# A change to a kernel

A Trainium2 kernel in raw Bass. Each change is traced through the code before it is run; then its result is given, and at the end why.

## The inputs

From the reference program:

~~~python
D_MODEL = 1024
BATCH = 1
SEQ = 512
DEPTH = 2
N_GROUPS = 4
GROUP = D_MODEL // N_GROUPS
CHUNK = 64
HGRN_HEADS = 4
GLA_HEADS = 4
GLA_KEY = GROUP // (2 * GLA_HEADS)
GLA_GATE_RANK = 16
GLA_GATE_NORM = 16.0
RWKV_HEADS = 4
RWKV_HEAD = GROUP // RWKV_HEADS
RWKV_DECAY_RANK = 64
RWKV_A_RANK = 64
RWKV_V_RANK = 32
RWKV_GATE_RANK = 160
RWKV_LNX_EPS = 64e-5
RET_HEADS = 4
RET_KEY = GROUP // RET_HEADS
ROPE_BASE = 10000.0
HGRN_COLS = (GROUP, GROUP, GROUP, GROUP)
GLA_COLS = (GLA_HEADS * GLA_KEY, GLA_HEADS * GLA_KEY, GROUP, GLA_GATE_RANK, GROUP)
RWKV_COLS = (GROUP, GROUP, GROUP, RWKV_DECAY_RANK, RWKV_A_RANK, RWKV_GATE_RANK)
RET_COLS = (GROUP, GROUP, GROUP, GROUP)
MIXER_COLS = (sum(HGRN_COLS), sum(GLA_COLS), sum(RWKV_COLS), sum(RET_COLS))
IN_COLS = sum(MIXER_COLS)
FFN_DENSE = 2816
N_EXPERTS = 8
TOP_K = 2
FFN_EXPERT = 1408
N_DENSE = (DEPTH + 1) // 2
N_MOE = DEPTH // 2
DN_ALPHA = (2.0 * DEPTH) ** 0.25
DN_BETA = (8.0 * DEPTH) ** -0.25
DEPTH_2 = 1
def setup_inputs(seed=0):
    out = dict(first_inputs(seed))
    for name, value in second_inputs(seed + 1).items():
        if name != "x":
            out[name + "_2"] = value
    return out
def setup_inputs(seed=0):
    import zlib
    import numpy as np
    out = dict(_drawn_inputs(seed))
    spreads = {}
    factors = {'hgrn_lb_logits': 2.89,
     'hgrn_norm_g': 21.505,
     'gla_gate_b': 3.937,
     'gla_norm_g': 18.705,
     'rwkv_w2': 3.565,
     'rwkv_a0': 3.14,
     'rwkv_k_k': 8.0,
     'rwkv_k_a': 5.276,
     'rwkv_r_k': 4.347,
     'rwkv_lnx_g': 28.781,
     'rwkv_lnx_b': 8.0,
     'rwkv_v0': 61.192,
     'conv_b_2': 2.984,
     'b_rg_2': 40.306,
     'b_ig_2': 22.272,
     'sinks_2': 4.179,
     'ffn2_post_g_2': 3.734,
     'rwkv_v1': 8.0,
     'rwkv_v2': 8.0}
    for name, (base, spread) in spreads.items():
        noise = np.random.default_rng([zlib.crc32(name.encode()), seed]).standard_normal(out[name].shape)
        drawn = base * np.exp(spread * noise) if base else spread * noise
        out[name] = jnp.asarray(drawn.astype(out[name].dtype))
    for name, factor in factors.items():
        out[name] = (out[name] * factor).astype(out[name].dtype)
    return out
~~~

## The kernel

This version passes the check below. Parts that the changes do not touch are left out, as marked.

~~~python
import numpy as np
import concourse.bass as bass
from concourse import mybir
F32 = mybir.dt.float32
I32 = mybir.dt.int32
U32 = mybir.dt.uint32
ACT = mybir.ActivationFunctionType
ALU = mybir.AluOpType
AX = mybir.AxisListType
P = 128
SEQ = 512
D = 1024
TT = SEQ // P
DT = D // P
# ... lines 15 to 28 left out
HQ, HF, GQ, GK, RR, RK, RV, RWA, RG, RQ, RKK = 0, 2, 4, 5, 6, 8, 10, 12, 13, 15, 17
LOW = RG + 1
GLR_ROW = 32
two_tiles = lambda tile: [("F", tile, 0, 128), ("F", tile + 1, 128, 128)]
IN_PIECES = [[(1808, 256)], [(2064, 256)], [(2320, 256)], [(2576, 256)], [(2832, 32), (1536, 96)],
             [(0, 256)], [(256, 256)], [(1024, 256)], [(2864, 256)], [(3120, 256)],
             [(512, 512, 0)], [(512, 512, 4)], [(1280, 256, 0), (1552, 256, 0)], [(1280, 256, 4), (1552, 256, 4)], [(3376, 512, 0)], [(3376, 512, 4)]]
IN_UNITS = [two_tiles(RR), two_tiles(RK), two_tiles(RV), two_tiles(RWA), [("F", LOW, 0, 128)],
# ... lines 37 to 39 left out
PRAW, PSPL = 2, 3
# ... lines 41 to 48 left out
TOKW = 1536
# ... lines 50 to 60 left out
HT0 = TOK0 + TT * TOKW
# ... lines 62 to 114 left out
CF = {}
for _name, _n in (("ident", 128), ("headcol", 8), ("invf", 1), ("iota8", 8), ("token", TT)):
    CF[_name] = (sum(n for _, n in CF.values()), _n)
NCF = sum(n for _, n in CF.values())
# ... lines 119 to 129 left out
IN_RING = 2
# ... lines 131 to 138 left out
    def up(self, n=1, times=1):
        self.sent += n * times
        return self.sem, n
    def at(self, n):
        return self.sem, self.base + n
# ... lines 144 to 158 left out
    def sig(self, name):
        return self.k.sig(f"{self.name}_{name}")
class Early:
    def __init__(self, k, load, loaded, n, raw, split):
        self.k, self.nc, self.load, self.loaded, self.n, self.raw, self.split = k, k.nc, load, loaded, n, raw, split
    def sp_load(self):
        self.load(self.nc.sync)
    def act_round(self):
        nc = self.nc
        nc.scalar.wait_ge(*self.loaded.at(self.n))
        nc.scalar.activation(self.split[:, 0], self.raw, ACT.Copy).then_inc(*self.k.sig("early_rounded_part").up())
    def dve_rest(self, here=False):
        nc = self.nc
        if here:
            nc.vector.wait_ge(*self.k.sig("early_rounded_part").at(1))
        nc.vector.tensor_tensor(self.split[:, 1], self.raw, self.split[:, 0].bitcast(F32), ALU.subtract).then_inc(*self.k.sig("early_rest").up())
class HeadStart:
# ... lines 176 to 196 stand in the diff
    def norm(self, O, SQ, gate, out, eps, small, center=False, gain=None, add=None):
        self.O, self.SQ, self.gate, self.out, self.eps, self.gain, self.add, self.center = O, SQ, gate, out, eps, gain, add, center
        SM, N = self.k.SM, TT * NHEAD
# ... lines 200 to 207 left out
    def dve_centre(self):
# ... lines 209 to 212 left out
        nc.vector.tensor_tensor(self.o3, self.o3, self.per_head(self.mean), ALU.subtract).then_inc(*self.centred.up())
# ... lines 214 to 240 left out
class Linear(HeadNorm):
# ... lines 242 to 248 left out
        self.S = k.area(G_S, 2048)
        self.Z = [k.area(o, GROUP) for o in Z]
        self.turned, self.kt_ready, self.out_mm, self.o_ready, self.z_mm, self.z_ready, self.gate_ready = (self.sig(n) for n in (
            "keys_and_diagonal_products", "keys_and_diagonal_ready", "output_products", "outputs_ready", "state_products", "state_ready", "output_gate_ready"))
    def out_at(self, c):
        return self.k.bank(2 + c % 2, GROUP)
    def pe_turn(self):
        nc, PS = self.nc, self.k.PS
        self.keys_done(nc.tensor)
        for c in range(TT - 1):
            for j in range(self.T):
                o = G_PS + (c * self.T + j) * P
                mm = nc.tensor.transpose(PS[:, o:o + P], self.K[:, j * SEQ + c * P:j * SEQ + (c + 1) * P], self.k.cf("ident"))
        mm.then_inc(*self.turned.up())
# ... lines 263 to 320 left out
        self.l, self.q, self.K, self.D, self.op, self.before = l, q, key, D, op, before
# ... lines 322 to 333 left out
    def at(self, l):
        return G_PS + (l % 2) * 1024
# ... lines 336 to 401 left out
        block = self.D[l].rearrange("p (m u) -> p m u", u=2)
# ... lines 403 to 426 left out
        S = self.S.rearrange("p (n i) -> p n i", i=P)
# ... lines 428 to 452 left out
class Hgrn(Decay):
    def __init__(self, k, l, before):
# ... lines 455 to 458 left out
        at = [G_D + 1024 - (2048 >> i) for i in range(1, LEVELS)]
        D = [f] + [k.area(at[i], 512 >> i) for i in range(LEVELS - 1)] + [dec]
# ... lines 461 to 505 left out
class Gla(Decay):
    def __init__(self, k, l, before):
        super().__init__(k, "gla")
        at = [G_D + 1024 - (1024 >> i) for i in range(LEVELS + 1)]
        D = [k.area(at[i], 512 >> i) for i in range(LEVELS + 1)]
# ... lines 511 to 516 left out
        self.loaded, self.gate_mm, self.biased, self.softplus, self.gate_open = (self.sig(n) for n in (
            "w2_loaded", "gate_product", "gate_biased", "softplus_done", "gate_open"))
    def sp_load(self):
        self.nc.sync.dma_start(self.w2, self.k.ap["gla_gate_w2"][self.l]).then_inc(*self.loaded.up(16))
# ... lines 521 to 556 left out
class Retention(Linear):
# ... lines 558 to 567 left out
        self.loaded, self.swapped, self.cosines, self.rotated, self.mms, self.kd_ready, self.s_ready = (self.sig(n) for n in (
            "tables_loaded", "rotary_swapped", "cosine_parts_ready", "rotary_ready", "score_products", "decayed_keys_ready", "scores_ready"))
# ... lines 570 to 572 left out
    def sp_load(self):
        sp, k = self.nc.sync, self.k
        sp.dma_start(self.sn, k.rotary[0]).then_inc(*self.loaded.up(16))
        sp.dma_start(self.cs, k.rotary[1]).then_inc(*self.loaded.up(16))
        sp.dma_start(self.tab, k.ap["ret_c"]).then_inc(*self.loaded.up(16))
# ... lines 578 to 635 left out
class RwkvFront(Part):
# ... lines 637 to 655 left out
    def bank(self, b, n=HALF):
        return self.k.PS[:, R_PS + b * HALF:R_PS + b * HALF + n]
# ... lines 658 to 663 left out
    def beside(self, eng, p):
        nc, l = self.nc, self.l
        if (eng is nc.scalar or eng is nc.vector) and p in (4, 5) or eng is nc.tensor and p == 6:
# ... lines 667 to 714 left out
    def sp_load(self):
        sp, ap, l, n = self.nc.sync, self.k.ap, self.l, self.loaded
        sp.dma_start(self.w2a2[0:64, :], ap["rwkv_w2"][l]).then_inc(*n.up(16))
        sp.dma_start(self.w2a2[64:128, :], ap["rwkv_a2"][l]).then_inc(*n.up(16))
        if l > 0:
            sp.dma_start(self.v1, ap["rwkv_v1"][l - 1].rearrange("(a p) n -> p a n", p=P)).then_inc(*n.up(16))
            sp.dma_start(self.v2, ap["rwkv_v2"][l - 1]).then_inc(*n.up(16))
# ... lines 722 to 798 left out
                mm = nc.tensor.transpose(self.bank(2 + j)[:, c * P:(c + 1) * P], heads, self.k.cf("ident"))
# ... lines 800 to 867 left out
class Rwkv(HeadNorm):
# ... lines 869 to 879 left out
        self.tokens = [k.area(R_TOK + 1024 * i, TT, GROUP) for i in range(4)]
# ... lines 881 to 896 left out
    def bank(self, b, n=HALF):
        return self.k.PS[:, R_PS + b * HALF:R_PS + b * HALF + n]
# ... lines 899 to 905 left out
        sp, ap, l, n = self.nc.sync, self.k.ap, self.l, self.g2_loaded
# ... lines 907 to 919 left out
        a, b, _, _ = self.pairs[i]
# ... lines 921 to 932 left out
        _, _, out, m = self.pairs[i]
# ... lines 934 to 938 left out
    def pe_turn(self, i):
        nc = self.nc
        if i > 0:
            nc.tensor.wait_ge(*self.copied.at(i))
        for c in range(TT):
            for j in range(2):
                o = R_PS + 2 * HALF + c * GROUP + j * P
                mm = nc.tensor.transpose(self.k.PS[:, o:o + P], self.turns[i][:, j * SEQ + c * P:j * SEQ + (c + 1) * P], self.k.cf("ident"))
        mm.then_inc(*self.turned.up())
# ... lines 948 to 983 left out
                mm = nc.tensor.transpose(self.bank(h)[:, c * P:(c + 1) * P], self.U[:, h, c, :], self.k.cf("ident"))
# ... lines 985 to 1069 left out
        _, BT, KT, VT = self.tokens
# ... lines 1071 to 1137 left out
class Lru(Part):
# ... lines 1139 to 1156 left out
    def sp_load(self):
        sp = self.nc.sync
        sp.wait_ge(*self.zeroed.at(2))
        for w, name in ((self.Wr, "w_rg_2"), (self.Wi, "w_ig_2")):
            src = self.k.ap[name][0].rearrange("(j b) i o -> b i j o", b=2)
            for b in range(2):
                a = slice(b * HD, (b + 1) * HD)
                sp.dma_start(w[a, :, a], src[b]).then_inc(*self.loaded.up(16))
# ... lines 1165 to 1290 left out
class Attention(Part):
# ... lines 1292 to 1297 left out
        self.S = [k.area(14336 + 1024 * i, HG, 256) for i in range(2)]
# ... lines 1299 to 1302 left out
        (self.loaded, self.mms, self.p_in, self.p_out, self.turned, self.pt_ready, self.o_mm, self.o_ready, self.sq, self.var_ready, self.root, self.y_mm, self.hi, self.lo) = (
            self.sig(n) for n in (
                "tables_loaded", "score_products", "softmax_ready", "softmax_exped", "probabilities_turned", "probabilities_ready", "output_products", "outputs_ready",
                "squares_summed", "variance_ready", "root_ready", "outputs_turned", "outputs_hi_ready", "outputs_lo_ready"))
# ... lines 1307 to 1314 left out
    def sp_load(self):
        sp, ap = self.nc.sync, self.k.ap
        sp.dma_start(self.MA, ap["window"]).then_inc(*self.loaded.up(16))
        sp.dma_start(self.snk, ap["rows"][13, 0:QH].partition_broadcast(P)).then_inc(*self.loaded.up(16))
# ... lines 1319 to 1327 left out
    def pe_turn(self, u):
        nc = self.nc
        nc.tensor.wait_ge(*self.p_out.at(2 * u + 1))
        if u > 0:
            nc.tensor.wait_ge(*self.pt_ready.at(u))
        for h in range(self.HG):
            for b in range(self.w0(u) // P, 2):
                o = 6 * HALF + (2 * h + b) * P
                mm = nc.tensor.transpose(self.k.PS[:, o:o + P], self.S[u % 2][:, self.slot(h), b * P:(b + 1) * P], self.k.cf("ident"))
        mm.then_inc(*self.turned.up())
# ... lines 1338 to 1409 left out
                mm = nc.tensor.transpose(self.k.bank(4 + j)[:, t * P:(t + 1) * P], self.O[:, t, j * P:(j + 1) * P], self.k.cf("ident"))
# ... lines 1411 to 1432 left out
class RowTail(Part):
    behind = 1
    def __init__(self, k, rows, early=None, start=None):
        super().__init__(k, "tail")
        self.rows, self.early, self.start = rows, early, start
        self.gain, self.second = k.area(TAIL_ROW, D), k.area(TAIL_RAW, D)
# ... lines 1439 to 1441 left out
        self.hi, self.lo, self.done, self.added, self.normed, self.turned, self.parts, self.moved = (self.sig(n) for n in (
            "slices_hi_ready", "slices_lo_ready", "row_tile_products", "second_half_added", "rows_normed", "turned_to_feature", "feature_tile_split", "feature_tile_copied"))
# ... lines 1444 to 1454 left out
    def sp_second(self):
        sp = self.nc.sync
        sp.wait_ge(*self.hi.at(2))
        sp.wait_ge(*self.lo.at(2))
        sp.dma_start(self.second, self.rows[1].partition_broadcast(P)).then_inc(*self.second_in.up(16))
# ... lines 1460 to 1463 left out
    def dve_slice(self, j):
        dve = self.nc.vector
        dve.wait_ge(*self.hi.at(j + 1))
        dve.tensor_tensor(self.k.TSPL[:, j, 1, :], self.raw[:, j, :], self.k.TSPL[:, j, 0, :].bitcast(F32), ALU.subtract).then_inc(*self.lo.up())
# ... lines 1468 to 1479 left out
    def pe_turn(self, t):
        nc, KH = self.nc, DT // 2
        if t == 0:
            self.banks_free(nc.tensor)
        if t >= 2:
            nc.tensor.wait_ge(*self.moved.at(2 * (t - 1)))
        for b in range(2):
            nc.tensor.wait_ge(*self.normed.at(2 * t + b + 1))
            for k in range(KH):
# ... lines 1489 to 1498 stand in the diff
            nc.scalar.wait_ge(*self.turned.at(2 * t + b + 1))
            nc.scalar.activation(self.x(0, t, b), self.turn_bank(t, b).rearrange("p (k n) -> p k n", n=P), ACT.Copy).then_inc(*self.parts.up())
    def dve_rests(self, t):
        nc = self.nc
        for b in range(2):
            nc.vector.wait_ge(*self.parts.at(2 * t + b + 1))
            nc.vector.tensor_tensor(self.x(1, t, b), self.turn_bank(t, b).rearrange("p (k n) -> p k n", n=P), self.x(0, t, b).bitcast(F32), ALU.subtract).then_inc(*self.moved.up())
class LayerTail(RowTail):
    def __init__(self, k, rows, early, start=None):
# ... lines 1508 to 1512 left out
    def bank_free(self):
        return self.added.at(2)
# ... lines 1515 to 1517 left out
    def dve_tile(self, t):
        nc, s, H = self.nc, self.dve, self.k.H
# ... lines 1520 to 1524 left out
        nc.vector.tensor_tensor(y, y, self.k.bank(t), ALU.add).then_inc(*self.added.up())
        nc.vector.wait_ge(*self.added.at(t + 1))
# ... lines 1527 to 1535 left out
        if t > 0:
            self.dve_rests(t - 1)
    def dve_end(self):
        self.dve_rests(TT - 1)
# ... lines 1540 to 1548 left out
class RootTail(RowTail):
    behind = 2
    def __init__(self, k, rows, factor, early=None, junk=TAIL_RAW + 4 * HALF, start=None):
        super().__init__(k, rows, early, start)
        small = lambda i: k.area(TAIL_SMALL + TT * i, TT)
        self.first_sum, self.second_sum, self.r, self.new_first, self.new_second, self.r2 = (small(i) for i in range(6))
        self.scale, self.pre = 1.0 / (D * factor * factor), len(rows) > 1
        self.junk = [k.area(junk + i * HALF, HALF) for i in range(3)]
        self.first_sq, self.second_sq, self.var, self.root, self.added_up, self.new_sq, self.new_var, self.new_root, self.stored = (self.sig(n) for n in (
# ... lines 1558 to 1563 stand in the diff
        return x[:, t:t + 1]
    def half(self, x, b):
        return x[:, b * HALF:(b + 1) * HALF]
    def act_first(self, t):
# ... lines 1568 to 1577 left out
    def act_tile(self, t):
        nc, k = self.nc, self.k
        nc.scalar.wait_ge(*self.added.at(t + 1))
# ... lines 1581 to 1606 left out
    def dve_add(self, t):
        nc, y = self.nc, self.half(self.k.H[:, t, :], 1)
        nc.vector.wait_ge(*self.done.at(t + 1))
        nc.vector.tensor_tensor(y, y, self.k.bank(t), ALU.add).then_inc(*self.added.up())
# ... lines 1611 to 1618 left out
    def dve_pre_norm(self, t):
# ... lines 1620 to 1624 left out
        for b in range(2):
            nc.vector.scalar_tensor_tensor(self.half(self.k.H[:, t, :], b), self.half(self.k.X2[:, t, :], b), self.col(self.r2, t), self.half(self.second, b),
                                           ALU.mult, ALU.mult).then_inc(*self.normed.up())
    def dve_tile(self, t):
        nc, s, k = self.nc, self.dve, self.k
        y, bank, r = k.H[:, t, :], self.scratch(t), self.col(self.r, t)
        self.dve_add(t)
        if t > 0 and self.pre:
            self.dve_new_variance(t - 1)
        nc.vector.wait_ge(*self.added.at(t + 1))
# ... lines 1635 to 1637 left out
        if t > 0 and self.pre:
            self.dve_new_factor(t - 1)
        nc.vector.wait_ge(*self.root.at(t + 1))
        s.link(nc.vector.reciprocal(r, r))
# ... lines 1642 to 1650 stand in the diff
            last = TT - 1
            self.dve_new_variance(last)
            self.dve_new_factor(last)
            self.dve_pre_norm(last)
            for t in range(TT - 2, TT):
                self.dve_rests(t)
    def sp_store(self):
        sp = self.nc.sync
        for t in range(TT):
            for b in (range(2) if t == TT - 1 else (slice(0, 2),)):
                n = b + 1 if t == TT - 1 else 2
                cols = slice(b * HALF, (b + 1) * HALF) if t == TT - 1 else slice(0, D)
# ... lines 1663 to 1665 left out
class OutTail(RootTail):
    def __init__(self, k, rows, rl, ra, early, start):
        super().__init__(k, rows, 1.0, early, junk=SECOND_ROW + D, start=start)
        self.second, self.rl, self.ra = k.area(SECOND_ROW, D), rl, ra
# ... lines 1670 to 1672 left out
    def bank_free(self):
        return self.added.at(TT)
# ... lines 1675 to 1680 left out
    def sp_second(self):
        self.nc.sync.dma_start(self.second, self.rows[1].partition_broadcast(P)).then_inc(*self.second_in.up(16))
# ... lines 1683 to 1692 left out
    def dve_add(self, t):
# ... lines 1694 to 1696 left out
        nc.vector.scalar_tensor_tensor(y, self.other_bank(t), self.col(self.ra, t), y, ALU.mult, ALU.add).then_inc(*self.added.up())
class MixOut(Part):
    def __init__(self, k, w, row_g, row_b, mixers, early=None, ahead=None, router=None, start=None):
        super().__init__(k, "out")
        self.w, self.rows, self.early, self.ahead, self.router, self.start = w, (row_g, row_b), early, ahead, router, start
        self.R, self.L, self.H, self.E = self.mixers = mixers
# ... lines 1703 to 1708 left out
        self.loaded = [k.sig(f"w_piece_loaded{r}") for r in range(PRAW)]
        (self.hi, self.lo, self.turned, self.parts, self.moved, self.products, self.added, self.rows_in, self.var, self.root, self.normed) = (self.sig(n) for n in (
            "w_piece_hi_ready", "w_piece_lo_ready", "outputs_then_tiles_turned", "outputs_then_tiles_rounded", "outputs_then_tiles_split",
            "column_half_products", "column_half_added", "rows_loaded", "variance_ready", "root_ready", "rows_normed"))
        if router is not None:
            self.routed, self.router_in = k.sig("router_products"), k.sig("moe_router_loaded")
    GROUPS = (0, 3, 2, 1)
    last = TT - 1
    OWN = DT
    def split(self, m):
        return self.moved.at(2 * self.GROUPS.index(m) + 2)
    def group_bank(self, m, b):
        return self.k.bank((4 if m in (1, 2) else 6) + b)
    def sp_first_pieces(self):
        sp, k = self.nc.sync, self.k
# ... lines 1724 to 1728 left out
        sp, k = self.nc.sync, self.k
# ... lines 1730 to 1752 left out
                mm = nc.tensor.transpose(self.group_bank(m, b)[:, t * P:(t + 1) * P], self.Y[:, t, (2 * m + b) * P:(2 * m + b + 1) * P], self.k.cf("ident"))
# ... lines 1754 to 1761 left out
    def dve_group(self, m):
        nc, XR, n = self.nc, self.k.XR, 2 * self.GROUPS.index(m)
# ... lines 1764 to 1793 left out
    def pe_first_half(self):
# ... lines 1795 to 1805 left out
        nc.tensor.wait_ge(*self.split(3))
        for t in range(TT):
            self.pe_group_products(3, t)
        nc.tensor.wait_ge(*self.split(2))
# ... lines 1810 to 1813 left out
        nc.tensor.wait_ge(*self.split(1))
        for t in range(TT):
            self.pe_group_products(1, t).then_inc(*self.products.up())
    def pe_turn(self, t):
        nc, KH = self.nc, DT // 2
        if t == 0:
            nc.tensor.wait_ge(*self.added.at(TT))
        elif t >= 2:
            nc.tensor.wait_ge(*self.moved.at(self.OWN + 2 * (t - 1)))
        for b in range(2):
            nc.tensor.wait_ge(*self.normed.at(2 * t + b + 1))
            for k in range(KH):
                mm = nc.tensor.transpose(self.turn_bank(t, b)[:, k * P:(k + 1) * P], self.k.H[:, t, (b * KH + k) * P:(b * KH + k + 1) * P], self.k.cf("ident"))
            mm.then_inc(*self.turned.up())
    def turn_bank(self, t, b):
        return self.k.bank(2 * (t % 2) + b)
    def pe_route(self, t):
# ... lines 1831 to 1833 left out
        nc.tensor.wait_ge(*self.moved.at(self.OWN + 2 * t + 2))
# ... lines 1835 to 1837 left out
    def pe_second_half(self):
        router, last = self.router, self.last
        for t in range(TT):
# ... lines 1841 to 1845 left out
                    self.pe_route(t - 2)
            mm.then_inc(*self.products.up())
            if t > 0:
                self.pe_turn(t - 1)
# ... lines 1850 to 1857 stand in the diff
        nc, k, KH, rs = self.nc, self.k, DT // 2, self.rs
        for p in range(2, 4):
            self.act_piece(p)
        if self.early is not None:
            nc.scalar.wait_ge(*self.products.at(TT))
            self.early.act_round()
        for t in range(TT):
            nc.scalar.wait_ge(*self.var.at(t + 1))
            nc.scalar.activation(rs[:, t:t + 1], rs[:, t:t + 1], ACT.Sqrt).then_inc(*self.root.up())
            for b in range(2):
                bank = self.turn_bank(t, b).rearrange("p (k n) -> p k n", n=P)
                nc.scalar.wait_ge(*self.turned.at(self.OWN + 2 * t + b + 1))
                if self.router is None:
                    nc.scalar.activation(k.XR[:, 0, b * KH:(b + 1) * KH, t * P:(t + 1) * P], bank, ACT.Copy).then_inc(*self.parts.up())
                else:
                    nc.scalar.activation(k.HT[:, b * KH:(b + 1) * KH, t * P:(t + 1) * P], bank, ACT.Copy).then_inc(*self.moved.up())
    def dve_tile_rests(self, t):
        nc, k, KH = self.nc, self.k, DT // 2
        for b in range(2):
            nc.vector.wait_ge(*self.parts.at(self.OWN + 2 * t + b + 1))
            x = [k.XR[:, i, b * KH:(b + 1) * KH, t * P:(t + 1) * P] for i in range(2)]
            nc.vector.tensor_tensor(x[1], self.turn_bank(t, b).rearrange("p (k n) -> p k n", n=P), x[0].bitcast(F32), ALU.subtract).then_inc(*self.moved.up())
    def dve_first_half(self):
# ... lines 1881 to 1883 left out
        for t in range(TT):
            y = k.H[:, t, 0:HALF]
            nc.vector.wait_ge(*self.products.at(t + 1))
            nc.vector.scalar_tensor_tensor(y, y, ALPHA, k.bank(t), ALU.mult, ALU.add).then_inc(*self.added.up())
        for t in range(TT):
            nc.vector.wait_ge(*self.added.at(t + 1))
# ... lines 1890 to 1892 left out
    def dve_second_half(self):
        nc, k, s = self.nc, self.k, self.dve
        H, st, mv, rs = k.H, self.st, self.mv, self.rs
        nc.vector.wait_ge(*self.rows_in.at(32))
        for t in range(TT):
            y = H[:, t, HALF:D]
            nc.vector.wait_ge(*self.products.at(TT + t + 1))
            nc.vector.scalar_tensor_tensor(y, y, ALPHA, k.bank(4 + t), ALU.mult, ALU.add).then_inc(*self.added.up())
            nc.vector.wait_ge(*self.added.at(TT + t + 1))
# ... lines 1902 to 1918 left out
class Kernel:
    def __init__(self, nc, ap):
        self.nc, self.ap, self.counts, self.spare, self.made = nc, ap, {}, {}, 0
        self.rotary = nc.dram_tensor("rotary", (2, P, SEQ), F32, kind="Internal").ap()
        self.tokens = nc.dram_tensor("tokens", (SEQ, D), F32, kind="Internal").ap()
# ... lines 1924 to 1964 left out
    def sig(self, name):
        if name not in self.counts:
            if name not in self.spare and (self.made < MOST_SIGNALS or name.startswith(LASTING)):
                self.spare[name], self.made = Signal(self.nc, f"{name}_{self.made}"), self.made + 1
            self.counts[name] = self.spare.pop(name if name in self.spare else next(iter(self.spare)))
        return self.counts[name]
# ... lines 1971 to 1978 left out
    def cf(self, name):
        a, n = CF[name]
        return self.CF[:, a:a + n]
# ... lines 1982 to 1984 left out
    def bank(self, b, n=HALF):
        return self.PS[:, b * HALF:b * HALF + n]
    def first_units(self, gate, up, kind="ffn", n=2):
        def ahead(sp):
            for r in range(n):
                for u, w in enumerate((gate, up)):
                    sp.dma_start(self.GRAW[:, r, u * D:(u + 1) * D].rearrange("p (k f) -> p k f", k=DT),
                                 w[:, r * P:(r + 1) * P].rearrange("(k p) f -> p k f", p=P)).then_inc(*self.sig(f"{kind}_gate_up_loaded{r}").up(16))
# ... lines 1993 to 2002 left out
    def piece_start(self):
        return HeadStart(self, (0, 1), lambda u, s, d: self.WEARLY[:, s, d * PW + u * P:d * PW + (u + 1) * P])
    def early_piece(self, w, pieces):
        n = DT * sum(c for _, c in pieces[0])
        early = Early(self, lambda sp: self.load_piece(sp, w, pieces, EARLY_RAW, 0), self.sig("w_piece_loaded0"), 16 * len(pieces[0]),
                      self.area(EARLY_RAW, DT * PW)[:, 0:n], self.WEARLY[:, :, 0:n])
        early.second = lambda sp: self.load_piece(sp, w, pieces, HT0, 1)
        return early
    def stage_ffn(self, passes, gate_w, up_w, down_w, factor, make_tail, start=None):
        nc, H, XR, HID, TMP = self.nc, self.H, self.XR, self.HID, self.TMP
# ... lines 2013 to 2034 left out
        with nc.Block() as block:
# ... lines 2036 to 2175 left out
            def _(dve):
# ... lines 2177 to 2201 left out
                for i in range(passes):
                    for f in range(FU):
# ... lines 2204 to 2210 left out
                        nc.vector.tensor_tensor(HID[:, 1, f, :], TMP[:, f % 2, :], HID[:, 0, f, :].bitcast(F32), ALU.subtract).then_inc(*hid_lo.up())
# ... lines 2212 to 2231 left out
                if early is not None:
                    early.dve_rest(here=True)
# ... lines 2234 to 2243 left out
            a = a.rearrange("p (a b c) -> p a b c", b=dims[1], c=dims[2])
        return a
    def ft(self, i, n=1):
# ... lines 2247 to 2268 stand in the diff
        self.close()
    def stage_to_feature(self, src, dst, scale=None, split=None, ahead=None, early=None):
        nc, PS = self.nc, self.PS
        turned, moved, parts = self.sig("turned_to_feature"), self.sig("feature_tile_copied"), self.sig("feature_tile_split")
        ident = self.cf("ident")
        with nc.Block() as block:
            @block.sync
            def _(sp):
                if ahead is not None:
                    ahead(sp)
            @block.tensor
            def _(pe):
                for k in range(DT):
                    for t in range(TT):
                        mm = nc.tensor.transpose(PS[:, k * HALF + t * P:k * HALF + (t + 1) * P], src[:, t, k * P:(k + 1) * P], ident)
                    mm.then_inc(*turned.up())
            @block.scalar
            def _(act):
                for k in range(DT):
                    act.wait_ge(*turned.at(k + 1))
                    if split is not None:
                        nc.scalar.activation(split[:, 0, k, :], self.bank(k), ACT.Copy, scale=1.0 if scale is None else scale(k)).then_inc(*parts.up())
                    elif k % 2 == 0:
                        nc.scalar.activation(dst[:, k, :], self.bank(k), ACT.Copy, scale=1.0 if scale is None else scale(k)).then_inc(*moved.up())
            @block.vector
            def _(dve):
                if early is not None:
                    early.dve_rest()
                for k in range(DT):
                    if split is not None:
                        dve.wait_ge(*parts.at(k + 1))
                        nc.vector.scalar_tensor_tensor(split[:, 1, k, :], self.bank(k), 1.0 if scale is None else scale(k), split[:, 0, k, :].bitcast(F32),
                                                       ALU.mult, ALU.subtract).then_inc(*moved.up())
                    elif k % 2 == 1:
                        dve.wait_ge(*turned.at(k + 1))
                        if scale is None:
                            nc.vector.tensor_copy(dst[:, k, :], self.bank(k)).then_inc(*moved.up())
                        else:
                            nc.vector.tensor_scalar(dst[:, k, :], self.bank(k), scale(k), None, ALU.mult).then_inc(*moved.up())
# ... lines 2308 to 2314 left out
    def first_pieces(self, w, pieces, raw_at):
        return lambda sp: [self.load_piece(sp, w, pieces, raw_at, p) for p in range(PRAW)]
    def stage_stream(self, w, pieces, units, raw_at, copy_out, engines=2, row=None, shift=None, beside=None, ring=PSPL, banks=8, early=0, start=None):
        nc, XR = self.nc, self.XR
# ... lines 2319 to 2333 left out
        turn = lambda j: turns[j]
# ... lines 2335 to 2347 left out
        with nc.Block() as block:
# ... lines 2349 to 2362 left out
            def _(pe):
                for i, (p, u, t) in enumerate(flat):
# ... lines 2365 to 2376 left out
                    for k in range(0 if start is not None and p == 0 else nk):
                        if kind == "F":
                            out = self.bank(j % banks)[0:n, :]
                            trio = [(ws[0][:, k, :], XR[:, 0, k, :]), (ws[0][:, k, :], XR[:, 1, k, :]), (ws[1][:, k, :], XR[:, 0, k, :])]
                        else:
                            out = self.bank(j % banks, n)
                            xs = [XR[:, s, k0 + k, t * P:(t + 1) * P] for s in range(2)]
                            trio = [(xs[0], ws[0][:, k, :]), (xs[0], ws[1][:, k, :]), (xs[1], ws[0][:, k, :])]
# ... lines 2385 to 2394 left out
            def _(act):
                j = 0
                for p in range(len(pieces) + 1):
                    if early <= p < len(pieces):
                        act.wait_ge(*loaded[p % PRAW].at(dmas(p)))
                        if p >= ring:
                            act.wait_ge(*used.at(p - ring + 1))
                        nc.scalar.activation(place(p)[:, 0, 0:size[p]], raw[:, p % PRAW, 0:size[p]], ACT.Copy).then_inc(*hi.up())
                    while j < len(sums) and sums[j][0] < p:
                        if shifted[j]:
                            act.wait_ge(*done.at(j + 1))
                            out, _, own = shift(sums[j][1])
                            nc.scalar.activation(out, self.bank(j % banks), ACT.Copy, scale=own).then_inc(*scaled.up())
                        elif turn(j) == 0:
                            act.wait_ge(*done.at(j + 1))
                            copy_out(0, sums[j][1], sums[j][2], j).then_inc(*copied[0].up())
# ... lines 2411 to 2414 left out
            def _(dve):
                j = 0
                for p in range(len(pieces) + 1):
                    if early <= p < len(pieces):
                        split_waits(dve, p, hi)
                        nc.vector.tensor_tensor(place(p)[:, 1, 0:size[p]], raw[:, p % PRAW, 0:size[p]],
                                                place(p)[:, 0, 0:size[p]].bitcast(F32), ALU.subtract).then_inc(*lo.up())
                    while j < len(sums) and sums[j][0] < p:
                        if shifted[j]:
                            dve.wait_ge(*scaled.at(sum(shifted[:j + 1])))
                            out, before, _ = shift(sums[j][1])
                            nc.vector.scalar_tensor_tensor(out[:, 1:SEQ], self.bank(j % banks)[:, 0:SEQ - 1], before, out[:, 1:SEQ], ALU.mult, ALU.add).then_inc(*copied[1].up())
                        elif turn(j) == 1:
                            dve.wait_ge(*done.at(j + 1))
                            copy_out(1, sums[j][1], sums[j][2], j).then_inc(*copied[1].up())
                        j += 1
                    if beside is not None:
                        beside(dve, p)
            @block.gpsimd
            def _(pool):
                if beside is not None:
                    beside(pool, None)
        self.close()
    def project(self, w, pieces, units, row, ft, tok, l=None, beside=None, start=None):
        nc = self.nc
        banks = 8 if l is None else 4
        def copy_out(engine, u, t, j):
            kind, where, _, n = u
            b = j % banks
            out, src = (ft(where)[0:n, :], self.bank(b)[0:n, :]) if kind == "F" else (tok(where, n)[:, t, :], self.bank(b, n))
            return nc.vector.tensor_copy(out, src) if engine else nc.scalar.activation(out, src, ACT.Copy)
        def shift(u):
            i = u[1] - RR
# ... lines 2448 to 2454 stand in the diff
        pos = n1.bitcast(I32)
        loaded, step, angles, trig, stored = (self.sig(n) for n in ("positions_loaded", "dve_steps", "angles_ready", "sines_ready", "rotary_stored"))
        MAGIC = 12582912.0
# ... lines 2458 to 2460 left out
        def turn(dve, turn):
            s = Steps(dve, step)
            s.link(nc.vector.tensor_scalar(n1, ang, 1.0 / (2.0 * np.pi), turn, ALU.mult, ALU.add))
            s.link(nc.vector.tensor_scalar(n1, n1, MAGIC, None, ALU.add))
            s.link(nc.vector.tensor_scalar(n1, n1, MAGIC, None, ALU.subtract))
# ... lines 2466 to 2468 left out
            s.link(nc.vector.tensor_scalar(x, x, turn * 2.0 * np.pi, None, ALU.add))
            nc.vector.tensor_scalar(x, x, LIM, -LIM, ALU.min, ALU.max).then_inc(*angles.up())
        def beside(eng, p):
# ... lines 2472 to 2496 left out
    def row(self, i):
# ... lines 2498 to 2507 left out
            def _(sp):
                E.sp_load()
                L.sp_load()
                R.sp_gate_weights()
                sp.wait_ge(*R.g2_loaded.at(32))
                sp.wait_ge(*E.loaded.at(48))
                O.sp_first_pieces()
                O.sp_later()
# ... lines 2516 to 2787 left out
            def _(sp):
                sp.dma_start(G, row_g.partition_broadcast(P)).then_inc(*loaded.up(16))
                sp.dma_start(Bb, row_b.partition_broadcast(P)).then_inc(*loaded.up(16))
                if early is not None or ahead is not None:
                    sp.wait_ge(*loaded.at(32))
                if early is not None:
                    early.sp_load()
                if ahead is not None:
                    ahead(sp)
# ... lines 2797 to 2815 left out
            def _(act):
                act.wait_ge(*var_ready.at(1))
                nc.scalar.activation(rs, rs, ACT.Sqrt).then_inc(*root_ready.up())
                if early is not None:
                    early.act_round()
        self.close()
    def stage_router(self):
# ... lines 2823 to 2828 left out
        with nc.Block() as block:
            @block.sync
            def _(sp):
                sp.dma_start(self.tokens.rearrange("(t p) d -> p t d", p=P), self.H).then_inc(*rows.up(16))
                sp.wait_ge(*rows.at(16))
            @block.vector
            def _(dve):
# ... lines 2836 to 2838 left out
                nc.vector.tensor_tensor(lg, lg, bc(mx), ALU.subtract).then_inc(*centred.up())
# ... lines 2840 to 2852 left out
                iota = self.cf("iota8").unsqueeze(1).broadcast_to([P, TT, 8])
                for i, h in enumerate((hot, hot2)):
# ... lines 2855 to 2858 left out
            @block.scalar
            def _(act):
                act.wait_ge(*centred.at(1))
                nc.scalar.activation(pr, lg, ACT.Exp).then_inc(*exped.up())
# ... lines 2863 to 2870 stand in the diff
            def beside(eng, p):
# ... lines 2872 to 2878 stand in the diff
                dw = ap["ffn_w_down"][0].rearrange("(e f) d -> e f d", f=FPASS)
                early = self.early_unit(gw[0], uw[0])
                self.stage_mixers(l, ap["w_out"][l], rows[0], rows[1], early=early, start=self.unit_start((4, 5)))
                piece = self.early_piece(ap["w_in"][1], IN_PIECES)
                self.stage_ffn(2, lambda i: gw[i], lambda i: uw[i], lambda i: dw[i], ALPHA, lambda k: LayerTail(k, [rows[2], rows[3]], piece, self.piece_start()), self.unit_start((4, 5)))
            else:
                gwm, uwm, dwm = ap["moe_w_gate"][0], ap["moe_w_up"][0], ap["moe_w_down"][0]
                self.stage_mixers(l, ap["w_out"][l], rows[5], rows[6], ahead=self.first_units(gwm[0], uwm[0], "moe", FRING), router=ap["moe_router"][0])
                self.stage_router()
                self.stage_slots()
                self.stage_moe(lambda i, ahead=0: gwm[ahead:][i], lambda i, ahead=0: uwm[ahead:][i], lambda i: dwm[i])
# ... lines 2890 to 2902 left out
            def _(sp):
                sp.dma_start(self.IOTA, self.ap["slot_iota"].partition_broadcast(P)).then_inc(*iota_in.up(16))
                sp.wait_ge(*cleared.at(2))
                for i, x in enumerate(self.expert_rows):
                    sp.dma_start(x.rearrange("(e s) d -> e s d", s=ROWS_EACH)[:, ZERO_ROW, :], self.area(YMAIN0, 2, HALF)[0:N_EXPERTS, i, :]).then_inc(*stored[i].up(16))
                sp.wait_ge(*iota_in.at(16))
            @block.gpsimd
            def _(pool):
                pool.memset(self.area(YMAIN0, 2, HALF)[0:N_EXPERTS], 0.0).then_inc(*cleared.up())
                pool.memset(self.area(XR0 + D, D), 0.0).then_inc(*cleared.up())
            @block.scalar
            def _(act):
                for n in ("gate_up_hi_ready", "down_hi_ready", "silu_done", "hidden_hi_ready", "tokens_hi_ready", "main_rows_out", "tail_rests_moved"):
                    act.sem_inc(*self.sig("moe_" + n).up(8))
# ... lines 2917 to 2941 left out
            def _(pe):
                for n in ("gate_up_products", "down_products", "gathered"):
                    pe.sem_inc(*self.sig("moe_" + n).up(8))
                pe.wait_ge(*ready.at(1))
                flat = lambda x: x.rearrange("p t e -> p (t e)")
                nc.tensor.matmul(self.bank(0, 32), tri, flat(sel), start=True, stop=False)
                nc.tensor.matmul(self.bank(0, 32), ones, flat(selc), start=False, stop=True)
                nc.tensor.matmul(self.bank(1, 8), ones, tot, start=True, stop=True).then_inc(*mms.up())
        self.close()
    def stage_moe(self, gate_w, up_w, down_w):
# ... lines 2952 to 2992 left out
        with nc.Block() as block:
# ... lines 2994 to 3027 left out
            def _(pe):
                def gather():
                    ident = self.cf("ident")
# ... lines 3031 to 3104 left out
            def _(pool):
# ... lines 3106 to 3109 left out
                def find_places():
# ... lines 3111 to 3113 left out
                    split = lambda x: x.rearrange("p (i t) e -> p i t e", i=2)
# ... lines 3115 to 3332 left out
            def _(sp):
                sp.dma_start(self.PAR[:, 0:64], ap["par2"]).then_inc(*loaded.up(16))
                sp.wait_ge(*loaded.at(16))
            @block.vector
            def _(dve):
                nc.vector.tensor_copy(self.X2, self.H).then_inc(*copied.up())
# ... lines 3339 to 3366 left out
            def _(act):
                for t in range(TT):
                    nc.scalar.activation(H[:, t, :], X2[:, t, :], ACT.Square, accum_out=ss[:, t:t + 1]).then_inc(*sums.up())
                act.wait_ge(*var_ready.at(1))
                nc.scalar.activation(ss, ss, ACT.Sqrt).then_inc(*root_ready.up())
                act.wait_ge(*factor_ready.at(1))
                for t in (1, 3):
                    nc.scalar.activation(H[:, t, :], X2[:, t, :], ACT.Copy, scale=ss[:, t:t + 1]).then_inc(*normed.up())
            @block.vector
            def _(dve):
                s = Steps(dve, step)
                self.norm_factor(dve, s, ss, sums, var_ready, root_ready, 1)
                dve.sem_inc(*factor_ready.up())
                for t in (0, 2):
                    s(nc.vector.tensor_scalar(H[:, t, :], X2[:, t, :], ss[:, t:t + 1], None, ALU.mult))
# ... lines 3382 to 3389 left out
            def _(sp):
                A.sp_load()
                R.sp_load()
                sp.wait_ge(*R.conv.at(3))
                sp.wait_ge(*R.pool_conv.at(1))
                self.load_piece(sp, w, OUT_PIECES, FT0, 0)
                sp.wait_ge(*R.gated.at(1))
                self.load_piece(sp, w, OUT_PIECES, FT0, 1)
            @block.gpsimd
            def _(pool):
                R.pool_zero()
                R.pool_convolve(3)
                R.pool_inputs()
                R.pool_decay_squares()
# ... lines 3404 to 3478 left out
    def stage_out_two(self, w, rows, rl, ra, early, start):
        nc, XR, W = self.nc, self.XR, self.WOUT
# ... lines 3481 to 3485 left out
        with nc.Block() as block:
# ... lines 3487 to 3499 left out
            def _(pe):
                def products(p, t, out):
                    ws = [W[p % 3][:, s, :].rearrange("p (k c) -> p k c", k=KH) for s in range(2)]
                    for k in range(KH):
                        xs = [XR[:, s, (p % 2) * KH + k, t * P:(t + 1) * P] for s in range(2)]
                        for q, (a, b) in enumerate(((xs[0], ws[0]), (xs[0], ws[1]), (xs[1], ws[0]))):
                            mm = nc.tensor.matmul(out, a, b[:, k, :], start=k == 0 and q == 0, stop=k == KH - 1 and q == 2)
                    return mm
# ... lines 3508 to 3565 left out
    def block_two(self):
# ... lines 3567 to 3571 left out
        parts = self.gate_up_parts
# ... lines 3573 to 3585 left out
def shape_constants():
    ar = np.arange(P)
    j, i = ar[:, None], ar[None, :]
    cf = np.zeros((P, NCF), np.float32)
# ... lines 3590 to 3669 left out
~~~

## The check

Each version is built for the chip and then run in the instruction-level simulator with its race detector on. The run must end, and the outputs must be finite and agree with the reference within bounds. A version can fail by a data race, a semaphore race, a deadlock, NaN or inf, wrong values, a read of memory that it has not written, or a refusal by the build. The simulator fills memory that was never written with NaN and refuses most reads of bytes that still belong to an earlier tile. The race detector takes semaphore waits and drains, with what follows from them, as order. Queue order serves between TensorE's matmuls and transposes, except in the row-tile case below; on another engine it does not order a compute instruction's write after an earlier compute instruction's read, whatever the distance. It also counts as data races, when nothing orders them, two engines on one PSUM bank and 32-partition quadrant, reads included; two matmuls from different row tiles of one tiling mode into one bank and quadrant; and two Pool instructions in which different Q7 cores both read or both write the same 16 partitions, the cores being counted from each operand's start partition. A wait on an engine's compute instruction covers its earlier compute instructions. Most reads of SBUF or PSUM bytes last written under another tensor's name are refused, padding included.

## Change 1, to the kernel above

~~~diff
--- before.py
+++ after.py
@@ -176,21 +176,20 @@
     def __init__(self, k, banks, weights):
         self.k, self.nc, self.banks, self.weights = k, k.nc, banks, weights
         self.flip = int(banks[0] == 2)
-    def products(self, u, tokens, out=None):
-        k, out = self.k, self.k.bank(self.banks[u]) if out is None else out
-        for d in range(DT):
-            trio = ((0, 0), (0, 1), (1, 0))
-            for q, (i, j) in enumerate(trio):
+    def products(self, u, tokens, ds=range(DT)):
+        k, out = self.k, self.k.bank(self.banks[u])
+        for d in ds:
+            for q, (i, j) in enumerate(((0, 0), (0, 1), (1, 0))):
                 mm = self.nc.tensor.matmul(out[:, tokens], self.weights(u, i, d), k.XR[:, j, d, tokens], start=d == 0 and q == 0, stop=d == DT - 1 and q == 2)
         return mm
-    def pe_first_tokens(self, split, free):
+    def pe_ready(self, split, free):
         pe = self.nc.tensor
         pe.wait_ge(*self.k.sig("early_rounded_part").at(1))
         pe.wait_ge(*self.k.sig("early_rest").at(1))
         pe.wait_ge(*split)
         pe.wait_ge(*free)
-        for u in range(2):
-            self.products(u, slice(0, SEQ // 2))
+    def pe_first_tokens(self, u, ds=range(DT)):
+        self.products(u, slice(0, SEQ // 2), ds)
     def pe_last_tokens(self, u):
         return self.products(u, slice(SEQ // 2, SEQ))
 class HeadNorm(Part):
@@ -1489,10 +1488,13 @@
                 mm = nc.tensor.transpose(self.turn_bank(t, b)[:, k * P:(k + 1) * P], self.k.H[:, t, (b * KH + k) * P:(b * KH + k + 1) * P], self.k.cf("ident"))
             mm.then_inc(*self.turned.up())
     def pe_end(self):
-        for t in range(TT - self.behind, TT):
-            if t == TT - 1 and self.start is not None:
-                self.start.pe_first_tokens(self.moved.at(4), self.bank_free())
-            self.pe_turn(t)
+        start = self.start
+        self.pe_turn(TT - 2)
+        start.pe_ready(self.moved.at(4), self.bank_free())
+        start.pe_first_tokens(0)
+        start.pe_first_tokens(1, range(0, DT // 2))
+        self.pe_turn(TT - 1)
+        start.pe_first_tokens(1, range(DT // 2, DT))
     def act_turned(self, t):
         nc = self.nc
         for b in range(2):
@@ -1558,6 +1560,13 @@
             "first_half_squares", "second_half_squares", "variance_ready", "root_ready", "residual_added", "new_squares", "new_variance_ready", "new_root_ready", "output_stored"))
     def banks_free(self, pe):
         pe.wait_ge(*self.first_sq.at(TT))
+    def pe_end(self):
+        start = self.start
+        start.pe_ready(self.moved.at(4), self.bank_free())
+        start.pe_first_tokens(0)
+        self.pe_turn(TT - 2)
+        self.pe_turn(TT - 1)
+        start.pe_first_tokens(1)
     def bank_free(self):
         return self.added_up.at(4)
     def col(self, x, t):
@@ -1642,9 +1651,11 @@
         for b, part in enumerate((self.half(y, 0), bank)):
             x = self.half(k.X2[:, t, :], b)
             nc.vector.scalar_tensor_tensor(x, part, r, x, ALU.mult, ALU.add).then_inc(*self.added_up.up())
+        if t == TT - 1 and self.pre:
+            self.dve_rests(t - 2)
         if t > 0 and self.pre:
             self.dve_pre_norm(t - 1)
-        if t > 1 and self.pre:
+        if 1 < t < TT - 1 and self.pre:
             self.dve_rests(t - 2)
     def dve_end(self):
         if self.pre:
@@ -1850,8 +1861,12 @@
         if router is not None:
             self.pe_route(last - 1)
         if self.start is not None:
-            self.start.pe_first_tokens(self.moved.at(self.OWN + 4), self.added.at(TT + 2))
+            self.start.pe_ready(self.moved.at(self.OWN + 4), self.added.at(TT + 2))
+            self.start.pe_first_tokens(0)
+            self.start.pe_first_tokens(1, range(0, DT // 2))
         self.pe_turn(last)
+        if self.start is not None:
+            self.start.pe_first_tokens(1, range(DT // 2, DT))
         if router is not None:
             self.pe_route(last)
     def act_second_half(self):
@@ -2247,22 +2262,57 @@
         return self.A[:, FT0 + i * SEQ:FT0 + (i + n) * SEQ]
     def tok(self, col, n=GROUP):
         return self.area(TOK0, TT, TOKW)[:, :, col:col + n]
-    def stage_load(self, ahead):
-        nc, ap = self.nc, self.ap
-        loaded = self.sig("inputs_loaded")
+    def stage_begin(self, early, start):
+        nc, ap, XR, H = self.nc, self.ap, self.XR, self.H
+        rows_in = [self.sig(f"x_rows_loaded{t}") for t in range(TT)]
+        const_in, loaded, turned, parts, moved = (self.sig(n) for n in ("identity_loaded", "inputs_loaded", "turned_to_feature", "feature_tile_split", "feature_tile_copied"))
+        bank = lambda t, b: self.bank(2 * t + b)
+        part = lambda i, t, b: XR[:, i, b * (DT // 2):(b + 1) * (DT // 2), t * P:(t + 1) * P]
+        tile = lambda t, b: bank(t, b).rearrange("p (k n) -> p k n", n=P)
         with nc.Block() as block:
             @block.sync
             def _(sp):
-                sp.dma_start(self.H, ap["x"][0].rearrange("(t p) d -> p t d", p=P)).then_inc(*loaded.up(16))
-                sp.dma_start(self.CF[:, :], ap["const_f"]).then_inc(*loaded.up(16))
+                sp.dma_start(self.CF[:, :], ap["const_f"]).then_inc(*const_in.up(16))
+                early.sp_load()
+                for t in range(TT):
+                    sp.dma_start(H[:, t, :], ap["x"][0, t * P:(t + 1) * P, :]).then_inc(*rows_in[t].up(16))
+                early.second(sp)
                 sp.dma_start(self.PAR[:, 0:2 * NPAR], ap["par"]).then_inc(*loaded.up(16))
                 sp.dma_start(self.MASK, ap["const_i"]).then_inc(*loaded.up(16))
                 sp.dma_start(self.B[:, NCI * P + 1024:NCI * P + 1536], ap["const_g"]).then_inc(*loaded.up(16))
-                ahead(sp)
-                sp.wait_ge(*loaded.at(80))
+                sp.wait_ge(*loaded.at(48))
+            @block.tensor
+            def _(pe):
+                def turn(t):
+                    pe.wait_ge(*rows_in[t].at(16))
+                    for b in range(2):
+                        for k in range(DT // 2):
+                            d = b * (DT // 2) + k
+                            mm = nc.tensor.transpose(bank(t, b)[:, k * P:(k + 1) * P], H[:, t, d * P:(d + 1) * P], self.cf("ident"))
+                        mm.then_inc(*turned.up())
+                pe.wait_ge(*const_in.at(16))
+                turn(0)
+                turn(1)
+                turn(2)
+                start.pe_ready(moved.at(4), moved.at(2))
+                start.pe_first_tokens(0)
+                turn(3)
+                start.pe_first_tokens(1)
+            @block.scalar
+            def _(act):
+                early.act_round()
+                for t in range(TT):
+                    for b in range(2):
+                        act.wait_ge(*turned.at(2 * t + b + 1))
+                        nc.scalar.activation(part(0, t, b), tile(t, b), ACT.Copy).then_inc(*parts.up())
             @block.vector
             def _(dve):
-                dve.wait_ge(*loaded.at(80))
+                early.dve_rest(here=True)
+                for t in range(TT):
+                    for b in range(2):
+                        dve.wait_ge(*parts.at(2 * t + b + 1))
+                        nc.vector.tensor_tensor(part(1, t, b), tile(t, b), part(0, t, b).bitcast(F32), ALU.subtract).then_inc(*moved.up())
+                dve.wait_ge(*loaded.at(48))
                 for l in range(2):
                     a = PAR["mu"][0] + l * NPAR
                     nc.vector.tensor_scalar(self.SM[:, OWN_MU + 9 * l:OWN_MU + 9 * l + 9], self.PAR[:, a:a + 9], -1.0, 1.0, ALU.mult, ALU.add).then_inc(*self.sig("dve_steps").up())
@@ -2448,7 +2498,7 @@
             if l is None or u[0] != "F" or not 0 <= i < 9:
                 return None
             return ft(u[1]), self.par(l, "mu", i), self.SM[:, OWN_MU + 9 * l + i:OWN_MU + 9 * l + i + 1]
-        self.stage_stream(w, pieces, units, HT0, copy_out, row=row, shift=shift, beside=beside, ring=PSPL if l is None else IN_RING, banks=banks, early=0 if l == 0 else 1, start=start)
+        self.stage_stream(w, pieces, units, HT0, copy_out, row=row, shift=shift, beside=beside, ring=PSPL if l is None else IN_RING, banks=banks, early=1, start=start)
     def rotary_beside(self):
         nc, ap = self.nc, self.ap
         ang, n1, x = (self.area(ROT0 + SEQ * i, SEQ) for i in range(3))
@@ -2863,8 +2913,7 @@
         self.close()
     def block_one(self):
         ap = self.ap
-        self.stage_load(self.first_pieces(ap["w_in"][0], IN_PIECES, HT0))
-        self.stage_to_feature(self.H, None, split=self.XR)
+        self.stage_begin(self.early_piece(ap["w_in"][0], IN_PIECES), self.piece_start())
         for l in range(2):
             rows = ap["rows"]
             front, rotary = RwkvFront(self, l), self.rotary_beside() if l == 0 else None
@@ -2872,7 +2921,7 @@
                 front.beside(eng, p)
                 if rotary is not None:
                     rotary(eng, p)
-            self.project(ap["w_in"][l], IN_PIECES, IN_UNITS, rows[l * 5 + 4], self.ft, self.tok, l=l, beside=beside, start=self.piece_start() if l > 0 else None)
+            self.project(ap["w_in"][l], IN_PIECES, IN_UNITS, rows[l * 5 + 4], self.ft, self.tok, l=l, beside=beside, start=self.piece_start())
             if l == 0:
                 split = lambda w: w.rearrange("d (e f) -> e d f", f=FPASS)
                 gw, uw = split(ap["ffn_w_gate"][0]), split(ap["ffn_w_up"][0])
~~~

### Trace

1. The hunks, in order.
 - HeadStart: `products` takes a range `ds`. The waits move to `pe_ready`, and `pe_first_tokens(u, ds)` now issues one unit.
 - RowTail `pe_end`: the loop over `range(TT - self.behind, TT)` becomes a fixed list of `pe_turn(TT - 2)`, ready, products, `pe_turn(TT - 1)`, products. It touches the turn banks, `turned`, and the start banks.
 - RootTail: gets its own `pe_end`, with unit 0 before both turns and unit 1 after them. In `dve_tile(3)`, `dve_rests(1)` moves before `dve_pre_norm(2)`.
 - MixOut: unit 1 is split around `pe_turn(last)`.
 - `stage_load` plus one `stage_to_feature` become `stage_begin`, with all eight banks, XR, H, five named signals and four row signals.
 - `project` uses `early=1` for every layer. `block_one` gives layer 0 a piece start.

2. HeadStart. Flags are `start=d == 0 and q == 0` and `stop=d == DT - 1 and q == 2`. With `ds` 0..3 then 4..7, start is true only at d=0 and stop only at d=7. Does a transpose between the halves disturb the open group? In MixOut, `turn_bank(3, b)` is bank 2 or 3, while `unit_start((4, 5))` uses banks 4 and 5. The Trainium skill's PSUM page states that `first_mm` clears bits only in the bank written, so the group in bank 5 continues by adding. The split is sound.

3. MixOut waits. `pe_ready(self.moved.at(self.OWN + 4), self.added.at(TT + 2))` is the same pair as before. `added` at 6 means banks 4 and 5 have been read by the vector engine for t=0 and 1. XR tokens 0..255 are complete at `moved` 12. These two values close the bank and operand questions.

4. `stage_begin`, first trips. Turn(0) waits `rows_in[0]` 16 and `const_in` 16, and writes banks 0 and 1. The scalar engine waits `turned` 1 and 2, and the vector engine waits `parts` 1 and 2, so readers of one bank are in sequence. Tile 3 uses banks 6 and 7, so no bank is reused by turns. Before unit 0 writes bank 0, PE waits `moved` 4, hence banks 0..3 have been read and both XR parts of tokens 0..255 are written. Unit 1 writes bank 1 under the same wait. No race here.

5. `stage_begin`, early piece. PE waits `early_rounded_part` 1 and `early_rest` 1. The scalar engine issues `early.act_round()` first, and the vector engine issues `early.dve_rest(here=True)` first. Neither depends on a turn, so there is no cycle. The load is issued by SP after `const_f`. Whether EARLY_RAW or HT0 overlaps H or CF lies in left-out lines. The vector engine's later wait, `loaded.at(48)`, matches three DMAs of 16.

6. RootTail. Does unit 0 wait for something that needs turn(2)? `moved` 4 comes from `dve_rests(1)`, now before `dve_pre_norm(2)` in tile 3. Its input is turn(1), which belongs to the main loop because `behind = 2` left 2 and 3 to the end. The old code had turn(2) first and hence waited for pre-norm of tile 2. The new wait still follows tile 3's `added_up` increments on the vector engine. The place of `act_round` relative to `act_turned(2)` is left out, so that possible cycle cannot be decided.

7. RowTail `pe_end` for LayerTail. Which tiles does the unchanged loop turn? `RowTail` has `behind = 1`, and `class LayerTail(RowTail)` shows no class attribute before its `__init__`. The old end ran `range(TT - 1, TT)`, tile 3 alone. Each tile had to be turned for the passing version: `dve_tile(3)` runs `self.dve_rests(2)`, which waits `parts` 6, which needs `turned` 6. So tiles 0, 1 and 2 were turned before `pe_end`, giving `turned` = 6. The loop itself is left out, but the diff has no hunk on it or on `behind`.

8. Run the new end with that. `pe_turn(TT - 2)` is `pe_turn(2)` a second time. It waits `moved` 2 (tile 0) and `normed` 5 and 6, all already required by the first turn(2). It then writes `turn_bank(2, 0)` and `turn_bank(2, 1)` again and raises `turned` to 7 and 8.

9. Is there a wait for the readers of the first turn(2)? The readers are `act_turned(2)` after `turned` 5 and 6, and `dve_rests(2)` after `parts` 5 and 6. They signal `parts` 6 and `moved` 6. PE waits neither before the second transposes. TensorE queue order orders only its own two writes, so the bank is written while the scalar or vector engine may be reading it. That is an unordered access on one bank and quadrant, and the Trainium skill's PSUM page calls such an overlap a collision even where the data are equal.

10. Further consequence. For tile 3 the scalar engine waits `turned` 7 and 8, which the duplicate supplies. It can then copy `turn_bank(3, b)` before the real turn(3), which raises 9 and 10. `pe_turn(3)` waits `moved` 4 and its own `normed`, neither of which holds it behind the scalar engine's premature read. That is a second race on tile 3's turn bank, with tile 1's old contents going into XR.

11. Could the extra turn instead hang? Its waits are satisfiable and the counts only rise early, so no wait lacks an increment. All `turned` increments come from PE in order, so the semaphore has no competing writer.

12. `project` with `early=1`, l=0: piece 0 is not split in the stream, and `range(0 if start is not None and p == 0 else nk)` shows that the start's products replace it. The signal for piece 1 comes from `early.second`. This is consistent with layer 1's old use.

13. Weighing. The duplicate turn in LayerTail, reached through `stage_ffn` of layer 0, is unordered on every schedule against the scalar and vector reads of tile 2. The premature read of tile 3 comes after it, and wrong values would come later still. The remaining doubt is the unprinted loop and LayerTail's unprinted lines, which might hold another `behind` or an override. The forecast is a data race on a turn bank.

Verdict before the run: it fails with a data race (chance of passing: 15 in 100).

### Result

The version failed with a data race.

~~~text
PsumBankConflict: PSUM bank conflict (core 0): Activation READ(psum) and the earlier PE WRITE(psum) both use PSUM bank 4, partitions 0-31, and nothing orders them: the earlier instruction is PE instruction #3501 and engine Activation is only synchronized with PE instructions through #3493.
Prior Instruction I-5530 :  PE Matmult out=[dt.float32@psum_set+2432:[[4096, 128], [1, 128]]] in=[dt.float32@const_sb_51_set:[[149, 128], [1, 128]], dt.float32@h_tok_49_set+2432:[[4096, 128], [1, 128]]] start_tensor_calc=True stop_tensor_calc=True is_transpose=True tile_size=(128, 128) tile_position=(0, 0)  update:S[hgrn_state_ready_70]++1
Current Instruction I-5919 : ACT Activation wait:S[hgrn_state_ready_70]>=8 out=[dt.float32r@x_split_55_set+256:[[8192, 128], [512, 4], [1, 128]]] in=[dt.float32@psum_set+2048:[[4096, 128], [1, 512]], 0, 1, 0] func=ActivationFunctionType.Copy  update:S[hgrn_output_gate_ready_71]++1
~~~

## Trying a fix

Steps 7 to 9 found this. PE #3501 is the k=3 transpose of tile 2 into bank 4 in the repeated `pe_turn(TT - 2)`. The activation is ordered only through #3493, eight transposes earlier, likely the first turn's. The repair must turn tile 2 once, so the added call goes.

~~~diff
--- before.py
+++ after.py
@@ -1490,5 +1490,4 @@
     def pe_end(self):
         start = self.start
-        self.pe_turn(TT - 2)
         start.pe_ready(self.moved.at(4), self.bank_free())
         start.pe_first_tokens(0)
~~~

With one turn of tile 2, `turned` again reaches 6 before `pe_end` and 8 after it, so tile 3's readers count its own transposes. `moved` 4 comes from tile 1, so `pe_ready` needs no removed turn. The start's products keep their split around tile 3. The main doubt is `RootTail.pe_end`, which this run may not have reached: unit 0 now waits for the early piece before turn 2, and the place of its rounding is unprinted. Chance of passing: 82 in 100.

The patched version passed the check.

The pass confirms that the added turn was the fault. Without it, the copies of tile 3 wait for their own transposes. The patch cures the fault and gives up nothing of the change: unit 1 stays split around tile 3. The try's "likely the first turn's" rests on the left-out loop. The pass also answers the forecast's doubt about `RootTail.pe_end`, though no run tested that hunk alone, and the patched version was not run on a chip.

## Why change 1 failed

The deciding rule comes from the check, and the Trainium skill's PSUM page has it too: two engines on one bank and quadrant need an order. Before the change, `range(TT - self.behind, TT)` tied the end to what the main loop had left, so each tile was turned once and `turned`, with `parts` after it for the vector engine, ordered its readers behind the writes.

A chip is exposed too (not run): that page says a TensorE write overlapping a ScalarE read raises `PSUM_COLLISION`, and colliding reads mostly return wrong data.

The trace in hindsight. The forecast before the run was right. Step 7 decided it, by taking `behind = 1` and inferring that tiles 0, 1 and 2 were already turned; steps 8 and 9 gave the duplicate and the missing wait for the readers.

Step 7 rested on the left-out loop and the unprinted lines of `LayerTail`; the message and the repair bear it out. Step 10's second fault, tile 3 released by counts 7 and 8, goes with the removed call, though its "tile 1's old contents" rested on the unprinted `turn_bank`. The patched version's run also clears, for the check, the overlap doubt of step 5 and the cycle doubt of step 6.

To carry over. When a loop bounded by a class attribute is unrolled into fixed calls, run it for each subclass value and compare which tiles are handled. A repeated call shifts every later count on its semaphore, and it rewrites a bank under its readers where it has no wait that covers them.
